# A change to a kernel

A Trainium2 kernel in raw Bass. Each change is traced through the code before it is run; then its result is given, and at the end why.

## The inputs

From the reference program:

~~~python
D_MODEL = 1024
BATCH = 1
SEQ = 1024
DEPTH = 2
GLA_HEADS = 4
GLA_DK = 64
GLA_DV = 128
GLA_GATE_RANK = 16
GLA_TAU = 16.0
GLA_CHUNK = 64
MLA_HEADS = 4
MLA_NOPE = 128
MLA_ROPE = 64
MLA_V = 128
MLA_Q_RANK = 256
MLA_KV_RANK = 128
ROPE_THETA = 10000.0
ATTN_BLOCK = 128
D_GLA = GLA_HEADS * GLA_DV
D_MLA = MLA_HEADS * MLA_V
D_MIX = D_GLA + D_MLA
D_FF = 4 * D_MODEL
N_MOD = 6
RMS_EPS = 1e-6
IN_SIZES = (GLA_HEADS * GLA_DK, GLA_HEADS * GLA_DK, D_GLA, D_GLA, GLA_GATE_RANK,
            MLA_Q_RANK, MLA_KV_RANK, MLA_ROPE)
D_IN = sum(IN_SIZES)
DEPTH_2 = 1
HEAD_DIM = 64
D_ATTN = D_MODEL // 2
N_HEADS = D_ATTN // HEAD_DIM
DILATED_GROUPS = ((128, 1), (512, 4), (2048, 16))
N_GROUPS = len(DILATED_GROUPS)
N_QKV = 3 * N_GROUPS * N_HEADS * HEAD_DIM
D_HYENA = D_MODEL // 2
HYENA_ORDER = 2
FILTER_EMB = 33
FILTER_WIDTH = 64
DECAY_TARGET = 1e-2
FAST_DECAY_PCT = 0.3
SLOW_DECAY_PCT = 1.5
N_IN = N_QKV + D_ATTN + 3 * D_HYENA + D_HYENA + 2 * D_MODEL
LN_EPS = 1e-5
def setup_inputs(seed=0):
    out = dict(first_inputs(seed))
    for name, value in second_inputs(seed + 1).items():
        if name != "x":
            out[name + "_2"] = value
    return out
def setup_inputs(seed=0):
    import zlib
    import numpy as np
    out = dict(_drawn_inputs(seed))
    spreads = {}
    factors = {'gla_out_norm': 7.305,
     'q_a_norm': 8.0,
     'kv_a_norm': 8.0,
     'q_norm_nope': 8.0,
     'k_norm_nope': 8.0,
     'q_norm_rope': 8.0,
     'k_norm_rope': 8.0,
     'b_ada_2': 54.908,
     'b_in_2': 64.0,
     'conv_b_2': 64.0,
     'filt_freq_2': 13.216,
     'filt_bias_2': 25.211,
     'w_proj_attn_2': 10.452,
     'b_out_2': 64.0,
     'ln_b_2': 5.907,
     'filt_b2_2': 2.941,
     'filt_b3_2': 4.241}
    for name, (base, spread) in spreads.items():
        noise = np.random.default_rng([zlib.crc32(name.encode()), seed]).standard_normal(out[name].shape)
        drawn = base * np.exp(spread * noise) if base else spread * noise
        out[name] = __import__('jax').numpy.asarray(drawn.astype(out[name].dtype))
    for name, factor in factors.items():
        out[name] = (out[name] * factor).astype(out[name].dtype)
    return out
~~~

## The kernel

This version passes the check below. Parts that the changes do not touch are left out, as marked.

~~~python
import math
from contextlib import ExitStack
from dataclasses import dataclass
import numpy as np
import concourse.bass as bass
from concourse import mybir
from concourse.alu_op_type import AluOpType as ALU
F = mybir.dt.float32
R = mybir.dt.float32r
I32 = mybir.dt.int32
U8 = mybir.dt.uint8
ACT = mybir.ActivationFunctionType
AX = mybir.AxisListType
P = 128
HP = 64
S = 1024
# ... lines 17 to 29 left out
HALF = (slice(0, HS), slice(HS, S))
# ... lines 31 to 34 left out
    at = 0
# ... lines 36 to 61 left out
class Signal:
    every = []
    def __init__(self, sem):
        self.sem, self.n, self.at = sem, 0, {}
        Signal.every.append(self)
    def next(self, *event, by=1):
        self.n += by
        self.at[event] = self.n
        return self.sem, by
    def __getitem__(self, event):
        event = event if isinstance(event, tuple) else (event,)
# ... lines 73 to 84 left out
def in_order(*parts):
    live = [[next(p), i, p] for i, p in enumerate(parts)]
    while live:
        first = min(live, key=lambda x: x[:2])
        first[0] = next(first[2], None)
        if first[0] is None:
            live.remove(first)
TILE = 11.3
# ... lines 93 to 100 left out
def first_tile(at, step=2.4):
    return lambda k: at + step * k
def second_tile(at, step=2.4):
# ... lines 104 to 122 left out
def mlp_at(l, q):
    return norm_at(l, 1) + FIRST + TILE * q
def mlp_end(l, q):
    return mlp_at(l, 0) + 18.4 if q == 0 else mlp_at(l, q + 1)
SECOND = mlp_at(1, 64)
# ... lines 128 to 148 left out
    return HYENA + ORDER * o + SPECTRUM * (2 * m + cs)
def inverse_at(o, par, j):
    return HYENA + ORDER * o + 8 * SPECTRUM + 0.5 + TILE / 2 * (4 * par + j)
# ... lines 152 to 163 stand in the diff
    plan = [(("dft", cs, m), filter_tick(cs, m, 0)) for cs in range(2) for m in range(4)]
    for l in range(DEPTH):
        plan += [(("win", l, m), win_at(l, i) if i != 1 else win_at(l, 0) + 18.4) for i, m in enumerate(WIN_ORDER)]
        plan += [(("wout", l, part, m), wout_at(l, part, 2 * m)) for part in range(2) for m in range(4)]
        for g in range(4):
            plan += [(("up", l, g * 8 + m), mlp_at(l, 16 * g + m) if g or m != 1 else mlp_end(l, 0)) for m in range(8)]
            plan += [(("down", l, g * 8 + m), mlp_at(l, 16 * g + 8 + m)) for m in range(8)]
    plan += [(("win2", tile), project_at(p) if p != 1 else project_end(0, 1)) for p, tile in enumerate(PROJECTED)]
    plan += [(("win2", 36 + n), rest_at(n)) for n in range(20)]
    for o in range(2):
# ... lines 174 to 180 stand in the diff
    q += [(0, j, gla_at(0, 0) + 20 + 5.4 * (j - 16)) for j in range(16, 48)]
    q += [(1, j, mlp_at(0, j) + 4) for j in range(48)]
    q += [(2, j, mlp_at(1, 2 * j) + 4) for j in range(24)]
    return q
WEIGHTS = weight_plan()
TILE_OF = {}
# ... lines 187 to 189 left out
class Memory:
    def __init__(self, nc, top):
# ... lines 192 to 194 left out
        self.X = sb(top, "X", [P, 8, S])
# ... lines 196 to 201 left out
        self.ident, self.ones, self.onesbd, self.rotm = (self.const[:, i, :] for i in range(4))
# ... lines 203 to 207 left out
        self.rstat = sb(top, "rstat", [P, 24])
# ... lines 209 to 234 left out
        with ExitStack() as mix:
# ... lines 236 to 243 left out
            with ExitStack() as c:
                hi, lo = sb(c, "hi1", [P, 8, S], R), sb(c, "lo1", [P, 8, S], R)
# ... lines 246 to 272 left out
        with ExitStack() as c:
            hi, lo = sb(c, "hi2", [P, 8, S], R), sb(c, "lo2", [P, 8, S], R)
            with ExitStack() as c2:
                zq, rs = sb(c2, "zq2", [P, 4, S]), sb(c2, "rs2", [P, S])
# ... lines 277 to 321 left out
def build(nc, D, out):
    Signal.every.clear()
    top = ExitStack()
    with top:
        m = Memory(nc, top)
        def signal(name):
            return Signal(top.enter_context(nc.semaphore(name)))
        PS, X, raw, WH, WL, QK, VT = m.PS, m.X, m.raw, m.WH, m.WL, m.QK, m.VT
        ident, ones, vecs, mod, mod1 = m.ident, m.ones, m.vecs, m.mod, m.mod1
        bank = [PS[:, b, :] for b in range(8)]
        MODS = [mod[:, 0:48], mod[:, 48:96], mod[:, 96:120]]
        t_eps, t_ln_eps = m.col[:, 0:1], m.col[:, 1:2]
        def vc(name, i=0, rows=slice(0, P)):
            c = VCOLS[name] + i
            return vecs[rows, c:c + 1]
# ... lines 337 to 344 left out
        W_HI, W_LO, W_MM = signal("weights_high"), signal("weights_low"), signal("weights_multiplied")
        ADA_IN = [signal("ada_loaded_0"), signal("ada_loaded_1")]
        ADA_DOT, ADA_OK = signal("ada_dotted"), signal("modulation_ready")
# ... lines 348 to 358 left out
        NO_PE, NO_ACT, NO_DVE = signal("norm_pe"), signal("norm_act"), signal("norm_dve")
# ... lines 360 to 362 left out
        GL_PE, GL_ACT, GL_DVE = signal("gla_pe"), signal("gla_act"), signal("gla_dve")
        GL_WG, GL_POOL = signal("gla_gate_loaded"), signal("gla_pool")
        ML_PE, ML_ACT, ML_DVE = signal("mla_pe"), signal("mla_act"), signal("mla_dve")
        ML_W, ML_WKV, ML_ROPE = signal("mla_query_loaded"), signal("mla_key_value_loaded"), signal("mla_rope_loaded")
# ... lines 367 to 373 stand in the diff
        HY_PE, HY_ACT, HY_DVE = signal("hyena_pe"), signal("hyena_act"), signal("hyena_dve")
        W_TABLE, FBIAS_IN = signal("table_low"), signal("filter_bias_loaded")
        CB_IN = [signal("spectrum_loaded_0"), signal("spectrum_loaded_1")]
        R_IN = [signal("gates_loaded_0"), signal("gates_loaded_1")]
        MG_PE, MG_ACT, MG_DVE = signal("merge_pe"), signal("merge_act"), signal("merge_dve")
        XB_IN, XB2_IN = signal("x_back"), [signal("x_back_2_0"), signal("x_back_2_1")]
        FO_ACT, FO_DVE = signal("wout2_act"), signal("wout2_dve")
        FN_ACT, FN_DVE, OUT = signal("final_act"), signal("final_dve"), signal("out_stored")
        SPARE = m.const[:, :, :].rearrange("p a b -> p (a b)")
        def spare_pe(pe, b, n, x=SPARE):
            for _ in range(n):
                pe.matmul(bank[b], x[:, 0:P], x, start=True, stop=True)
        def spare_norm_pe(pe, l, part):
# ... lines 387 to 389 left out
            elif l:
                pe.wait_ge(*UP_DVE["x", 0, 3, 6])
            else:
                pe.wait_ge(*FI_DVE["sum", (1, 3), 1])
# ... lines 394 to 449 left out
        def ada_pool(pool):
# ... lines 451 to 508 left out
        def setup_pool(pool):
            yield 0.0
            pool.memset(m.ft[:, 0, :], 1.0).then_inc(*FE_POOL.next("ones"))
# ... lines 512 to 679 left out
        def filters_pool(pool):
            for cs, nt, at in FILTER_TICKS:
                yield FILTERS + 12 + at + 3
                pool.wait_ge(*FI_ACT["high", (cs, nt, 1)])
                pool.tensor_tensor(m.hl[:, nt, 1, :], m.ft[:, (2 * nt + 1) % 4, :], m.hh[:, nt, 1, :].bitcast(F),
                                   ALU.subtract).then_inc(*FI_POOL.next("low", (cs, nt, 1)))
# ... lines 686 to 818 left out
                dve.tensor_tensor(y, y, t, ALU.mult).then_inc(*NO_DVE.next("rs", l, part, hf))
# ... lines 820 to 872 left out
        def gemm_by_halves_pe(pe, j, at, hi, lo, b, free, step=1.4):
# ... lines 874 to 885 left out
        def gemm_pe(pe, j, at, hi, lo, b, first, free, step=1.4):
# ... lines 887 to 901 left out
        def half_done(j, hf):
            return W_MM[j] if hf else W_MM[j, "first half"]
# ... lines 904 to 912 left out
            def free(hf):
                if i > 1:
                    pe.wait_ge(*WI_ACT["evac", l, WIN_ORDER[i - 1 if i > 2 else 0], hf])
                elif l:
                    pe.wait_ge(*UP_DVE["x", 0, 3, 6 + i])
                else:
                    pe.wait_ge(*FI_DVE["sum", (1, 3), 1])
# ... lines 920 to 1294 left out
                    dve.tensor_tensor(x, x, m.vf[:, hd, HALF[hf]], ALU.mult).then_inc(*GL_DVE.next("gated", l, 2 * pr + hd, hf))
# ... lines 1296 to 1794 left out
        def mlp_tiles_pe(pe, l, tiles):
            hi, lo = m.norm2[:2]
            for q in tiles:
                g, up, n, j = mlp_key(l, q)
                at = first_tile(mlp_at(l, 0)) if q == 0 else second_tile(mlp_at(l, 0)) if q == 1 else mlp_at(l, q)
                def first(k, hf):
# ... lines 1801 to 1804 left out
                def free(hf):
                    if q > 1:
                        pe.wait_ge(*mlp_left(l, q - 2, hf))
                    elif q == 0:
                        pe.wait_ge(*WO_DVE["x", l, 7])
                    elif hf:
                        pe.wait_ge(*bank_left(l, mla_units(l)[0][0][-1]))
                    else:
                        pe.wait_ge(*AT_ACT["turned", l, 3, 3])
# ... lines 1814 to 1844 left out
        def mlp_dve(dve, l):
            for q in range(64):
# ... lines 1847 to 1849 left out
                if up:
# ... lines 1851 to 1857 left out
                    for hf in range(2):
                        yield at + 0.6 + 0.3 * hf
                        dve.wait_ge(*UP_ACT["high", l, g, n, hf])
                        dve.tensor_tensor(m.al[:, n, HALF[hf]], m.rl[:, hf, :], m.ah[:, n, HALF[hf]].bitcast(F),
                                          ALU.subtract).then_inc(*UP_DVE.next("low", l, g, n, hf))
# ... lines 1863 to 1866 left out
                dve.wait_ge(*(UP_DVE["x", l, g - 1, n] if g else WO_DVE["x", l, n]))
                for hf in range(2):
                    if l and q == 63:
                        yield at + 0.2 - (0 if hf else TILE / 2)
                    dve.wait_ge(*half_done(j, hf))
# ... lines 1872 to 1875 left out
                for hf in range(2 if g == 3 and l == 0 and 0 < n < 7 else 0):
                    yield at + 0.6 + 0.3 * hf
                    acc = m.rl[:, hf, :]
                    dve.wait_ge(*UP_ACT["square", l, n, hf])
                    if n > 1:
                        dve.wait_ge(*UP_DVE["squares", l, n - 1, hf])
                    dve.tensor_tensor(acc, acc, m.sq1[:, :], ALU.add).then_inc(*UP_DVE.next("squares", l, n, hf))
# ... lines 1883 to 1894 left out
        LAYER = [Layer(SECOND, [m.Yb[:, i, :] for i in range(4)] + [m.X2[:, i, :] for i in range(4)], m.cond[:, :], halves_of_rl,
                       m.adab[:, 0, :], m.adab[:, 1, :], m.lmean[:, :], m.lrs[:, :], [m.ltmp[:, i, :] for i in range(2)], 4),
# ... lines 1897 to 1914 stand in the diff
                yield L.at + 0.1 + 2.9 * hf
                pe.wait_ge(*LS_DVE["sums", w, 7, hf])
                if hf == 0:
                    pe.wait_ge(*LS_ACT["shift", w])
                pe.matmul(bank[L.bank + hf], ones[:, :], L.sums[:, HALF[hf]], start=True, stop=True).then_inc(
# ... lines 1920 to 1941 stand in the diff
                act.activation(L.square if n else L.squares, L.d[n], ACT.Square, bias=0.0).then_inc(
# ... lines 1943 to 1964 stand in the diff
                act.activation(y, y, ACT.Exp, bias=0.0, scale=-0.5).then_inc(*ACT_OWN.next())
                act.wait_ge(*ACT_OWN.now())
                act.activation(a, y, ACT.Square, bias=0.0).then_inc(*LS_ACT.next("again", w, hf))
        def layer_dve(dve, w):
            L = LAYER[w]
# ... lines 1970 to 1999 stand in the diff
                    dve.tensor_tensor(L.squares[:, cs], L.squares[:, cs], L.square[:, cs], ALU.add).then_inc(
# ... lines 2001 to 2016 stand in the diff
                dve.wait_ge(*DVE_OWN.now())
# ... lines 2018 to 2035 stand in the diff
            for i in range(8):
                yield SECOND + 0.2 * i
                sp.wait_ge(*UP_DVE["x", 1, 3, i])
                sp.dma_start(D["sp_x"][i], X[:, i, :]).then_inc(*X_SAVED.next(2, by=16))
        def second_dve(dve):
# ... lines 2041 to 2049 stand in the diff
                dve.wait_ge(*LS_DVE["centred", 0, 0, hf])
                if hf == 0:
                    dve.wait_ge(*ADA_OK[2, 24])
                d = L.d[0][:, HALF[hf]]
                dve.scalar_tensor_tensor(out=d, in0=d, scalar=mod1[:, 0:1], in1=L.rs[:, HALF[hf]], op0=ALU.mult,
                                         op1=ALU.mult).then_inc(*NO_DVE.next("scaled", 2, 0, hf))
            for i in range(1, 9):
# ... lines 2057 to 2063 stand in the diff
                                             op1=ALU.mult).then_inc(*NO_DVE.next("scaled", 2, i))
                b = i - 1
                for hf in range(1 if b else 2):
                    yield SECOND + (7.0 if b + hf == 0 else 9.0 if b == 0 else 11 + CENTRED * (i - 1))
                    cs, event = (slice(0, S), (2, b)) if b else (HALF[hf], (2, b, hf))
                    dve.wait_ge(*NO_ACT["high", event])
                    dve.scalar_tensor_tensor(out=m.lo3[:, b, cs], in0=L.d[b][:, cs], scalar=m2[:, b:b + 1],
                                             in1=m.hi3[:, b, cs].bitcast(F), op0=ALU.add, op1=ALU.subtract).then_inc(
                        *NO_DVE.next("low", *event))
                NO_DVE.at["low", 2, b] = NO_DVE.n
        def second_act(act):
            d = LAYER[0].d
            for hf in range(2):
                yield SECOND + 6.9 + 1.5 * hf
                act.wait_ge(*NO_DVE["scaled", 2, 0, hf])
                act.activation(m.hi3[:, 0, HALF[hf]], d[0][:, HALF[hf]], ACT.Identity, bias=m2[:, 0:1]).then_inc(
                    *NO_ACT.next("high", (2, 0, hf)))
            for i in range(1, 8):
                yield SECOND + 10.7 + CENTRED * (i - 1)
                act.wait_ge(*NO_DVE["scaled", 2, i])
                act.activation(m.hi3[:, i, :], d[i], ACT.Identity, bias=m2[:, i:i + 1]).then_inc(*NO_ACT.next("high", (2, i)))
# ... lines 2085 to 2098 left out
        def project_tiles_pe(pe, tiles):
            for p in tiles:
                def first(k, hf):
                    pe.wait_ge(*(NO_DVE["low", 2, k] if k else NO_DVE["low", 2, 0, hf]))
                def free(hf):
                    if p > 1:
                        pe.wait_ge(*PJ_ACT[p - 1 if p > 2 else 0, hf])
                    else:
                        pe.wait_ge(*UP_DVE["x", 1, 3, 6 + p])
# ... lines 2108 to 2312 left out
                    dve.tensor_tensor(MB[q], MB[q], DN, ALU.subtract).then_inc(*DA_DVE.next("less", u, q))
# ... lines 2314 to 2404 left out
                def free(hf):
                    if n > 1:
                        pe.wait_ge(*(RE_ACT["padded", n - 2, hf] if 4 <= n - 2 < 16 else RE_DVE["gated", n - 2, hf]))
                    elif n:
                        pe.wait_ge(*DA_DVE["scored", BLOCKS - 2])
                    else:
                        pe.wait_ge(*PJ_ACT[51, hf])
# ... lines 2412 to 2576 left out
                        dve.tensor_tensor(m.zc[:, cs, 1, :], a, b, ALU.subtract).then_inc(*HY_DVE.next("sum", o, mt, cs))
        def product_at(o, mt):
            return spectrum_end(o, mt, 1) + (5 if mt == 3 else 2)
        def product_pool(pool):
            for o in range(2):
                for mt in range(4):
                    n = 4 * o + mt
                    yield product_at(*((o, mt - 2) if mt > 1 else (0, mt + 2))) + 10 if n > 1 else HYENA - 0.2
                    if n > 1:
                        pool.wait_ge(*HY_DVE["multiplied", (o, mt - 2) if mt > 1 else (0, mt + 2)])
                    else:
                        for i in range(2):
                            pool.wait_ge(*FS_OUT[i][1, 3])
                        pool.wait_ge(*W_MM[TILE_OF["win2", 55][0]])
                    pool.dma_start(m.cb[:, mt % 2], D["sp_c"][o, mt]).then_inc(*CB_IN[mt % 2].next(n, by=16))
# ... lines 2592 to 2629 left out
        def inverse_act(act):
            for o in range(2):
                for par in range(2):
                    for j in range(4):
                        for k8 in (j, 4 + j):
                            yield spread_inverse_at(o, par, j) + 0.7 * (k8 > 3) - 0.7
                            act.wait_ge(*HY_DVE["product", (o, j)])
                            if par:
                                act.wait_ge(*W_MM[idft_tile(o, 0, j)])
                            else:
                                act.wait_ge(*W_MM[TILE_OF["dft", 1, 3][1 + o], k8])
                            act.activation(m.zh[:, k8, :], m.Yf[:, k8, par, :], ACT.Copy).then_inc(
                                *HY_ACT.next("spread", o, par, k8))
        def spread_inverse_dve(dve):
            for o in range(2):
                for par in range(2):
                    for j in range(4):
                        for k8 in (j, 4 + j):
                            yield (inverse_at(o, 0, 0) - 7.7 if par + j == 0 else spread_inverse_at(o, par, j)) + 0.1 * (k8 > 3)
                            dve.wait_ge(*HY_ACT["spread", o, par, k8])
                            dve.tensor_tensor(m.zl[:, k8, :], m.Yf[:, k8, par, :], m.zh[:, k8, :].bitcast(F),
                                              ALU.subtract).then_inc(*HY_DVE.next("spread", o, par, k8))
        def inverse_dve(dve):
            for o in range(2):
                for par in range(2):
                    for ct in range(4):
                        yield inverse_at(o, par, 4) + 0.75 * ct
                        zp = X[:, ct, par::2]
                        gp = X[:, 4 + ct, par::2] if o == 0 else X2[:, ct, par::2]
                        if ct == 0:
                            dve.wait_ge(*W_MM[idft_tile(o, par, 3)])
                            dve.wait_ge(*RE_DVE["gate", 19, 1])
                        dve.tensor_tensor(zp, bank[inverse_bank(o, par, ct)], gp, ALU.mult).then_inc(
                            *HY_DVE.next("filtered", o, par, ct))
        def inverse_pe(pe):
            for o in range(2):
                for par in range(2):
                    for j in range(4):
                        t = idft_tile(o, par, j)
                        wh, wl = weight_tile(t, 2)
# ... lines 2670 to 2703 left out
        def merge_act(act):
# ... lines 2705 to 2721 left out
        def merged_parts(i):
            return (m.hi5, m.lo5) if i < 4 else (m.hi4, m.lo4)
        def merged_act(act):
            for i in range(8):
                yield merged_at(i)
                act.wait_ge(*MG_DVE["merged", i])
                if i < 4:
                    act.wait_ge(*HY_DVE["filtered", 1, 1, 3])
                    act.wait_ge(*W_MM[idft_tile(1, 1, 3)])
                else:
                    act.wait_ge(*W_MM[TILE_OF["proj", 7][0]])
                act.activation(merged_parts(i)[0][:, i, :], X[:, i, :], ACT.Copy).then_inc(*MG_ACT.next("high", 1, i))
        def merge_pe(pe):
            for mt in range(8):
                j = TILE_OF["proj", mt][0]
                wh, wl = weight_tile(j)
# ... lines 2738 to 2752 left out
                mm.then_inc(*W_MM.next(j))
        def merge_dve(dve):
            for i in range(8):
                yield MERGE + (-4 + 0.9 * i if i < 4 else 3.2 + 1.2 * (i - 4))
                dve.wait_ge(*MG_ACT["high", 0, i])
                dve.tensor_tensor(m.lo4[:, i, :], Yb[:, i, :] if i < 4 else X[:, i - 4, :], m.hi4[:, i, :].bitcast(F),
                                  ALU.subtract).then_inc(*MG_DVE.next("low", 0, i))
            for mt in range(8):
                yield proj_at(mt + 1) + 0.2
                b0 = 4 * ((mt + 1) % 2)
                dve.wait_ge(*W_MM[TILE_OF["proj", mt][0]])
# ... lines 2764 to 2768 left out
                dve.wait_ge(*MG_DVE["gated", mt, 1])
                dve.tensor_tensor(X[:, mt, :], R_SLOT[mt % 2][:, 0, :], R_SLOT[mt % 2][:, 1, :], ALU.add).then_inc(
                    *MG_DVE.next("merged", mt))
        def merged_dve(dve):
            for i in range(8):
                hi, lo = merged_parts(i)
                yield merged_at(i) + 1
                dve.wait_ge(*MG_ACT["high", 1, i])
                if i < 4:
                    dve.wait_ge(*MG_DVE["low", 0, 3])
                dve.tensor_tensor(lo[:, i, :], X[:, i, :], hi[:, i, :].bitcast(F), ALU.subtract).then_inc(
                    *MG_DVE.next("low", 1, i))
        def wout2_sp(sp):
            for i in range(8):
                yield merged_at(i) + 2
                if i == 0:
                    sp.wait_ge(*X_SAVED[2])
# ... lines 2786 to 2867 stand in the diff
        def sp_program(sp):
            in_order(weights_sp(sp), setup_sp(sp), filter_spectra_sp(sp), rope_sp(sp), *per_layer(win_sp, sp),
                     *per_layer(gla_sp, sp), *per_layer(mla_sp, sp), *per_layer(wout_sp, sp),
# ... lines 2871 to 2877 left out
        def pe_program(pe):
            in_order(setup_pe(pe), filters_pe(pe), filter_spectra_pe(pe), *norms(norm_pe, pe), *norms(spare_norm_pe, pe), *[win_tile_pe(pe, l, 0) for l in range(DEPTH)], *per_layer(win_pe, pe),
                     *per_layer(win_values_pe, pe), *per_layer(gla_decays_pe, pe), *per_layer(gla_levels_pe, pe),
# ... lines 2881 to 2887 stand in the diff
                     *per_layer(gla_decays_dve, dve), *per_layer(gla_levels_dve, dve), *per_layer(gla_states_dve, dve), *per_layer(gla_exponents_dve, dve),
# ... lines 2889 to 2895 stand in the diff
                     *per_layer(gla_decays_act, act), *per_layer(gla_outputs_act, act), *per_layer(gla_squares_act, act),
# ... lines 2897 to 2905 stand in the diff
            program(COUNT)
        for s in Signal.every:
# ... lines 2908 to 2916 left out
    part, power = np.frexp(table)
# ... lines 2918 to 3027 left out
    d["wout2"] = tiles(x["w_out_2"][0])
# ... lines 3029 to 3050 left out
~~~

## The check

Each version is built for the chip and then run in the instruction-level simulator with its race detector on. The run must end, and the outputs must be finite and agree with the reference within bounds. A version can fail by a data race, a semaphore race, a deadlock, NaN or inf, wrong values, a read of memory that it has not written, or a refusal by the build. The simulator fills memory that was never written with NaN and refuses most reads of bytes that still belong to an earlier tile. The race detector takes semaphore waits and drains, with what follows from them, as order. Queue order serves between TensorE's matmuls and transposes, except in the row-tile case below; on another engine it does not order a compute instruction's write after an earlier compute instruction's read, whatever the distance. It also counts as data races, when nothing orders them, two engines on one PSUM bank and 32-partition quadrant, reads included; two matmuls from different row tiles of one tiling mode into one bank and quadrant; and two Pool instructions in which different Q7 cores both read or both write the same 16 partitions, the cores being counted from each operand's start partition. A wait on an engine's compute instruction covers its earlier compute instructions. Most reads of SBUF or PSUM bytes last written under another tensor's name are refused, padding included.

## Change 1, to the kernel above

~~~diff
--- before.py
+++ after.py
@@ -152,12 +152,11 @@
 MERGE = inverse_at(1, 1, 4)
 def proj_at(m):
     return MERGE + 0.3 + TILE * m
-def wout2_at(n):
-    return proj_at(8) + 0.5 + TILE * n
-FINAL = wout2_at(8)
-def shifted_at(w, n):
-    end = wout2_at(n + 1) if w else mlp_at(1, 57 + n)
-    return end + (8 if n == 0 else 2.5)
+def wout2_at(hf, n):
+    return proj_at(8) + 0.5 + TILE / 2 * (8 * hf + n)
+FINAL = wout2_at(2, 0)
+def shifted_at(n):
+    return mlp_at(1, 57 + n) + (8 if n == 0 else 2.5)
 PROJECTED = [t for u in range(12) for t in (4 * (u % 3) + u // 3, 12 + 4 * (u % 3) + u // 3, 24 + 4 * (u % 3) + u // 3, 56 + u)]
 PROJECTED += range(68, 72)
 def weight_plan():
@@ -174,7 +173,7 @@
         plan += [(("dft", cs, m), spectrum_at(o, m, cs)) for m in range(4) for cs in range(2)]
         plan += [(("idft", 4 * par + j), inverse_at(o, par, j)) for par in range(2) for j in range(4)]
     plan += [(("proj", m), proj_at(m)) for m in range(8)]
-    plan += [(("wout2", m), wout2_at(m)) for m in range(8)]
+    plan += [(("wout2", n), wout2_at(hf, n)) for hf in range(2) for n in range(8)]
     return plan
 def ada_plan():
     q = [(0, 8 * (j % 2) + j // 2, FILTERS + (28 + 4 * j if j < 6 else 70 + 3.8 * (j - 6))) for j in range(16)]
@@ -367,7 +366,7 @@
         AT_PE, AT_ACT, AT_DVE = signal("attend_pe"), signal("attend_act"), signal("attend_dve")
         WO_ACT, WO_DVE = signal("wout_act"), signal("wout_dve")
         UP_ACT, UP_DVE = signal("mlp_act"), signal("mlp_dve")
-        LS_PE, LS_ACT, LS_DVE = signal("ln_pe"), signal("ln_act"), signal("ln_dve")
+        LS_PE, LS_ACT, LS_DVE, LS_POOL = signal("ln_pe"), signal("ln_act"), signal("ln_dve"), signal("ln_pool")
         DI_IN, PJ_ACT, GH_OUT = signal("dist_loaded"), signal("project_act"), [signal("gate_stored_0"), signal("gate_stored_1")]
         DA_PE, DA_ACT, DA_DVE = signal("dilated_pe"), signal("dilated_act"), signal("dilated_dve")
         RE_ACT, RE_DVE = signal("rest_act"), signal("rest_dve")
@@ -1897,18 +1896,16 @@
                  Layer(FINAL, [X[:, i, :] for i in range(8)], m.X2[:, 0, :], m.X2[:, 1, :], m.X2[:, 2, :], m.X2[:, 3, :],
                        m.fmean[:, :], m.frs[:, :], [m.ftmp[:, i, :] for i in range(2)], 0)]
         def layer_input(e, w, n, hf):
-            e.wait_ge(*(FO_DVE["x", n, hf] if w else UP_DVE["x", 1, 3, n, hf]))
-        def last_less(w, hf):
-            return FO_DVE["x", 7, hf] if w else LS_DVE["less", 0, 7, hf]
+            e.wait_ge(*UP_DVE["x", 1, 3, n, hf])
         def two_banks(b):
             return PS[:, b:b + 2, :]
         def layer_pe(pe, w):
             L = LAYER[w]
-            yield shifted_at(w, 0) - 5
+            yield shifted_at(0) - 5
             for hf in range(2):
                 layer_input(pe, w, 0, hf)
                 if hf == 0:
-                    pe.wait_ge(*(MG_DVE["gated", 7, 1] if w else NO_DVE["rs", 1, 1]))
+                    pe.wait_ge(*NO_DVE["rs", 1, 1])
                 mm = pe.matmul(bank[L.bank + hf], ones[:, :], X[:, 0, HALF[hf]], start=True, stop=True)
             mm.then_inc(*LS_PE.next("shift", w))
             for hf in range(2):
@@ -1920,22 +1917,19 @@
                     *LS_PE.next("sum", w, hf))
                 yield L.at + 1.1 + 2.9 * hf
                 pe.wait_ge(*LS_DVE["squares", w, 7, hf])
-                if w == 0:
-                    pe.wait_ge(*AT_ACT[("out" if hf else "exp"), 1, 3, 4])
+                pe.wait_ge(*AT_ACT[("out" if hf else "exp"), 1, 3, 4])
                 pe.matmul(bank[L.bank + 2 + hf], ones[:, :], L.squares[:, HALF[hf]], start=True, stop=True).then_inc(
                     *LS_PE.next("squares", w, hf))
-            if w == 0:
-                pe.wait_ge(*UP_DVE["x", 1, 3, 6])
-                spare_pe(pe, 0, 4)
+            pe.wait_ge(*UP_DVE["x", 1, 3, 6])
+            spare_pe(pe, 0, 4)
         def layer_act(act, w):
             L = LAYER[w]
-            yield shifted_at(w, 0) - 2
+            yield shifted_at(0) - 2
             act.wait_ge(*LS_PE["shift", w])
-            if w == 0:
-                act.wait_ge(*ADA_DOT[119])
+            act.wait_ge(*ADA_DOT[119])
             act.activation(halves(L.shift), two_banks(L.bank), ACT.Copy, scale=1.0 / P).then_inc(*LS_ACT.next("shift", w))
             for n in range(7):
-                yield shifted_at(w, n) + 1.3
+                yield shifted_at(n) + 1.3
                 act.wait_ge(*LS_DVE["less", w, n])
                 if n > 1:
                     act.wait_ge(*LS_DVE["squares", w, n - 1])
@@ -1943,22 +1937,26 @@
                     *LS_ACT.next("square", w, n))
             for hf in range(2):
                 yield L.at + (1.7 if hf else -4.0)
-                act.wait_ge(*last_less(w, hf))
+                act.wait_ge(*LS_DVE["less", w, 7, hf])
                 if hf == 0:
                     act.wait_ge(*LS_DVE["squares", w, 6])
                 act.activation(L.square[:, HALF[hf]], L.d[7][:, HALF[hf]], ACT.Square, bias=0.0).then_inc(
                     *LS_ACT.next("square", w, 7, hf))
+        def stats_at(w, hf):
+            if w == 0:
+                return SECOND
+            return FINAL + 1.6 if hf else wout2_at(1, 0) + 4
         def layer_stats_act(act, w):
             L = LAYER[w]
-            yield L.at - 2.5
+            yield stats_at(w, 0) - 2.5
             act.preload_act_table_set(EXPLN)
             for hf in range(2):
                 a, v, y = L.tmp[0][:, HALF[hf]], L.tmp[1][:, HALF[hf]], L.rs[:, HALF[hf]]
-                yield L.at + 1.0 + 2.3 * hf
+                yield stats_at(w, hf) + 1.0 + (0 if w else 2.3) * hf
                 act.wait_ge(*LS_PE["sum", w, hf])
                 act.activation(a, bank[L.bank + hf], ACT.Square, bias=0.0, scale=1.0 / S).then_inc(*LS_ACT.next("mean square", w, hf))
                 act.activation(L.mean[:, HALF[hf]], bank[L.bank + hf], ACT.Copy, scale=1.0 / S).then_inc(*LS_ACT.next("mean", w, hf))
-                yield L.at + 3.9 + 2.0 * hf
+                yield stats_at(w, hf) + 3.9 + (0 if w else 2.0) * hf
                 act.wait_ge(*LS_DVE["variance", w, hf])
                 act.activation(y, v, ACT.Ln, bias=t_ln_eps).then_inc(*ACT_OWN.next())
                 act.wait_ge(*ACT_OWN.now())
@@ -1970,30 +1968,22 @@
             for n in range(8):
                 for hf in range(1 if n < 7 else 2):
                     cs, event = (HALF[hf], (w, n, hf)) if n == 7 else (slice(0, S), (w, n))
-                    yield shifted_at(w, n) if n < 7 else L.at + (0.9 if hf else -4.8)
+                    yield shifted_at(n) if n < 7 else L.at + (0.9 if hf else -4.8)
                     for h in (range(2) if n < 7 else (hf,)):
                         layer_input(dve, w, n, h)
-                    if w and n == 7:
-                        dve.tensor_tensor(L.sums[:, cs], L.sums[:, cs], L.d[n][:, cs], ALU.add).then_inc(
-                            *LS_DVE.next("sums", *event))
-                        yield L.at + (2.3 if hf else -3.0)
-                        dve.wait_ge(*LS_ACT["square", w, 7, hf])
-                        dve.tensor_tensor(L.squares[:, cs], L.squares[:, cs], L.square[:, cs], ALU.add).then_inc(
-                            *LS_DVE.next("squares", *event))
-                        continue
                     dve.wait_ge(*LS_ACT["shift", w])
-                    if w == n == 0:
+                    if n == 0:
                         dve.wait_ge(*W_MM[mlp_key(1, 55)[3]])
                     dve.tensor_tensor(L.d[n][:, cs], X[:, n, cs], L.shift[:, cs], ALU.subtract).then_inc(
                         *LS_DVE.next("less", *event))
                     if n == 0:
                         continue
                     dve.wait_ge(*LS_DVE.now())
-                    if w == 0 and n == 1:
+                    if n == 1:
                         dve.wait_ge(*UP_DVE["low", 1, 3, 7, 1])
                     was = L.d[0] if n == 1 else L.sums
                     dve.tensor_tensor(L.sums[:, cs], was[:, cs], L.d[n][:, cs], ALU.add).then_inc(*LS_DVE.next("sums", *event))
-                    yield shifted_at(w, n) + 3 if n < 7 else L.at + (2.3 if hf else -3.0)
+                    yield shifted_at(n) + 3 if n < 7 else L.at + (2.3 if hf else -3.0)
                     dve.wait_ge(*LS_ACT[("square",) + event])
                     if n > 1:
                         dve.wait_ge(*LS_DVE["squares", w, n - 1] if n < 7 else LS_DVE["squares", w, 6])
@@ -2001,16 +1991,16 @@
                         *LS_DVE.next("squares", *event))
         def layer_stats_dve(dve, w):
             L = LAYER[w]
-            for hf in range(2):
+            def variance(hf):
                 a, v, y = L.tmp[0][:, HALF[hf]], L.tmp[1][:, HALF[hf]], L.rs[:, HALF[hf]]
-                yield L.at + 1.5 + 2.1 * hf
+                yield stats_at(w, hf) + 1.5 + (0 if w else 2.1) * hf
                 dve.wait_ge(*LS_PE["squares", w, hf])
                 dve.wait_ge(*LS_ACT["mean square", w, hf])
                 dve.scalar_tensor_tensor(out=v, in0=bank[L.bank + 2 + hf], scalar=1.0 / S, in1=a, op0=ALU.mult,
                                          op1=ALU.subtract).then_inc(*LS_DVE.next("variance", w, hf))
-            for hf in range(2):
+            def root(hf):
                 a, v, y = L.tmp[0][:, HALF[hf]], L.tmp[1][:, HALF[hf]], L.rs[:, HALF[hf]]
-                yield L.at + 5.7 + 1.5 * hf
+                yield stats_at(w, hf) + 5.7 + (0 if w else 1.5) * hf
                 dve.wait_ge(*LS_ACT["again", w, hf])
                 dve.scalar_tensor_tensor(out=a, in0=v, scalar=LN_EPS, in1=a, op0=ALU.add, op1=ALU.mult).then_inc(
                     *DVE_OWN.next())
@@ -2018,18 +2008,21 @@
                 dve.tensor_scalar(a, a, -0.5, 1.5, ALU.mult, ALU.add).then_inc(*DVE_OWN.next())
                 dve.wait_ge(*DVE_OWN.now())
                 dve.tensor_tensor(y, y, a, ALU.mult).then_inc(*LS_DVE.next("rs", w, hf))
-        def centre_dve(dve, w, i, hf=None):
-            L = LAYER[w]
+            for part, hf in ((variance, 0), (root, 0), (variance, 1), (root, 1)) if w else \
+                    ((variance, 0), (variance, 1), (root, 0), (root, 1)):
+                yield from part(hf)
+        def centre_dve(dve, i, hf=None):
+            L = LAYER[0]
             cs = slice(0, S) if hf is None else HALF[hf]
             for h in range(2) if hf is None else (hf,):
-                dve.wait_ge(*LS_ACT["mean", w, h])
+                dve.wait_ge(*LS_ACT["mean", 0, h])
             if i == 7:
                 for h in range(2):
-                    dve.wait_ge(*LS_ACT["square", w, 7, h])
+                    dve.wait_ge(*LS_ACT["square", 0, 7, h])
             else:
-                dve.wait_ge(*LS_ACT["square", w, i])
+                dve.wait_ge(*LS_ACT["square", 0, i])
             dve.tensor_tensor(L.d[i][:, cs], L.d[i][:, cs], L.mean[:, cs], ALU.subtract).then_inc(
-                *LS_DVE.next("centred", w, i, *(() if hf is None else (hf,))))
+                *LS_DVE.next("centred", 0, i, *(() if hf is None else (hf,))))
         Yb, X2 = m.Yb, m.X2
         m2 = MODS[2]
         def second_sp(sp):
@@ -2041,9 +2034,9 @@
             L = LAYER[0]
             for hf in range(2):
                 yield SECOND + 3.4 + 1.2 * hf
-                centre_dve(dve, 0, 0, hf)
+                centre_dve(dve, 0, hf)
             yield SECOND + 6.8
-            centre_dve(dve, 0, 1)
+            centre_dve(dve, 1)
             for hf in range(2):
                 yield SECOND + 6.3 + 1.5 * hf
                 dve.wait_ge(*LS_DVE["rs", 0, hf])
@@ -2057,7 +2050,7 @@
                 if i < 8:
                     if i > 1:
                         yield SECOND + 8 + CENTRED * (i - 1)
-                        centre_dve(dve, 0, i)
+                        centre_dve(dve, i)
                     yield SECOND + 9.4 + CENTRED * (i - 1)
                     dve.wait_ge(*LS_DVE["centred", 0, i])
                     dve.scalar_tensor_tensor(out=L.d[i], in0=L.d[i], scalar=mod1[:, i:i + 1], in1=L.rs, op0=ALU.mult,
@@ -2786,82 +2779,153 @@
                 sp.wait_ge(*MG_DVE["low", 1, i])
                 sp.dma_start(X[:, i, :], D["sp_x"][i]).then_inc(*XB2_IN[i // 4].next(0, by=16))
         def wout2_pe(pe):
-            for n in range(8):
-                def free(hf):
-                    pe.wait_ge(*(FO_DVE["x", n - 2, hf] if n > 1 else MG_DVE["gated", 6, 1]))
-                j, b = TILE_OF["wout2", n][0], 4 + 2 * (n % 2)
+            order = [(0, 0, k) for k in range(6)] + [(0, 1, k) for k in range(6)]
+            order += [(0, n, k) for n in range(2) for k in (6, 7)]
+            order += [(hf, n, k) for hf in range(2) for n in range(8) for k in range(8) if hf or n > 1]
+            for x, (hf, n, k) in enumerate(order):
+                i, j = 8 * hf + n, TILE_OF["wout2", n][hf]
                 wh, wl = weight_tile(j)
-                order = [(k, hf) for hf in range(2) for k in range(8)] if n == 7 else \
-                        [(k, hf) for k in range(8) for hf in range(2)]
-                for x, (k, hf) in enumerate(order):
-                    hi, lo = merged_parts(k)
-                    yield wout2_at(n) + 0.7 * x
+                hi, lo = merged_parts(k)
+                b = bank[4 + i % 4]
+                yield wout2_at(0, 0) + TILE / 16 * x
+                if k == 0:
+                    pe.wait_ge(*W_LO[j])
+                    pe.wait_ge(*(FO_DVE["x", (i - 4) % 8, (i - 4) // 8] if i > 3 else MG_DVE["gated", 6, 1]))
+                if i == 0:
+                    pe.wait_ge(*MG_DVE["low", 1, k])
+                for w, r in ((wh, hi), (wh, lo), (wl, hi)):
+                    mm = pe.matmul(b, w[:, k, :], r[:, k, HALF[hf]], start=k == 0 and w is wh and r is hi,
+                                   stop=k == 7 and w is wl)
+                if k == 7:
+                    mm.then_inc(*W_MM.next(j))
+        BIAS = m.rstat[:, 0:8]
+        def last_at(hf, n):
+            return wout2_at(hf, n + 1) + (4.4 if hf == n == 0 else 0.2)
+        def last_less(n, hf):
+            return FO_DVE["x", n, hf] if n > 1 else LS_DVE["less", 1, n, hf]
+        def last_norm_pe(pe):
+            L = LAYER[1]
+            for hf in range(2):
+                yield wout2_at(hf, 2) + (2.9 if hf == 0 else -2.9)
+                pe.wait_ge(*FO_DVE["x", 0, hf])
+                pe.wait_ge(*MG_DVE["gated", 7, 1])
+                pe.matmul(bank[hf], ones[:, :], X[:, 0, HALF[hf]], start=True, stop=True).then_inc(*LS_PE.next("shift", 1, hf))
+                for x, (what, b) in enumerate((("sum", hf), ("squares", 2 + hf))):
+                    yield stats_at(1, hf) + (0.2 + 0.8 * x if hf else 0.1 + 0.1 * x)
+                    pe.wait_ge(*LS_DVE["squares" if x else "sums", 1, 7, hf])
                     if x == 0:
-                        pe.wait_ge(*W_LO[j])
-                    if n == 0:
-                        pe.wait_ge(*MG_DVE["low", 1, k])
-                    if k == 0:
-                        free(hf)
-                    for w, r in ((wh, hi), (wh, lo), (wl, hi)):
-                        mm = pe.matmul(bank[b + hf], w[:, k, :], r[:, k, HALF[hf]], start=k == 0 and w is wh and r is hi,
-                                       stop=k == 7 and w is wl)
-                    if k == 7:
-                        mm.then_inc(*W_MM.next(*((j,) if hf else (j, "first half"))))
-        BIAS = m.rstat[:, 0:8]
+                        pe.wait_ge(*LS_ACT["shift", 1, hf])
+                    pe.matmul(bank[b], ones[:, :], (L.squares if x else L.sums)[:, HALF[hf]], start=True, stop=True).then_inc(
+                        *LS_PE.next(what, 1, hf))
         def wout2_act(act):
             for n in range(8):
-                yield wout2_at(n if n else 1) + (3 if n else -1)
+                yield wout2_at(0, n) + 2
                 act.wait_ge(*XB2_IN[n // 4][0])
                 if n == 0:
                     act.wait_ge(*FO_DVE["bias"])
                 act.activation(X[:, n, :], X[:, n, :], ACT.Identity, bias=BIAS[:, n:n + 1], scale=ALPHA).then_inc(
                     *FO_ACT.next("residual", n))
+        def last_squares_act(act):
+            L = LAYER[1]
+            for hf in range(2):
+                yield wout2_at(hf, 2) + (3.9 if hf == 0 else -1.9)
+                act.wait_ge(*LS_PE["shift", 1, hf])
+                act.activation(L.shift[:, HALF[hf]], bank[hf], ACT.Copy, scale=1.0 / P).then_inc(*LS_ACT.next("shift", 1, hf))
+                for n in range(8):
+                    yield last_at(hf, max(n, 2 - hf) if n < 2 else n) + (0.9 if n > 1 else 2.0)
+                    act.wait_ge(*last_less(n, hf))
+                    if n > 1:
+                        act.wait_ge(*LS_POOL["squares", n - 1, hf])
+                    act.activation((L.square if n else L.squares)[:, HALF[hf]], X[:, n, HALF[hf]], ACT.Square, bias=0.0).then_inc(
+                        *LS_ACT.next("square", 1, n, hf))
+        def last_sums_pool(pool):
+            L = LAYER[1]
+            for hf in range(2):
+                for n in range(1, 7):
+                    yield last_at(hf, n) + 0.9
+                    if n == 1:
+                        pool.wait_ge(*last_less(0, hf))
+                    else:
+                        pool.wait_ge(*LS_POOL["sums", n - 1, hf])
+                    pool.wait_ge(*last_less(n, hf))
+                    was = X[:, 0, HALF[hf]] if n == 1 else L.sums[:, HALF[hf]]
+                    pool.tensor_tensor(L.sums[:, HALF[hf]], was, X[:, n, HALF[hf]], ALU.add).then_inc(
+                        *LS_POOL.next("sums", n, hf))
+                    yield last_at(hf, n) + 2.4
+                    pool.wait_ge(*LS_ACT["square", 1, n, hf])
+                    if n > 1:
+                        pool.wait_ge(*LS_POOL["squares", n - 1, hf])
+                    pool.tensor_tensor(L.squares[:, HALF[hf]], L.squares[:, HALF[hf]], L.square[:, HALF[hf]], ALU.add).then_inc(
+                        *LS_POOL.next("squares", n, hf))
         def wout2_dve(dve):
+            L = LAYER[1]
             yield proj_at(7)
             dve.wait_ge(*ADA_OK[2, 24])
             dve.tensor_tensor(BIAS, vecs[:, VCOLS["b_out"]:VCOLS["b_out"] + 8], m2[:, 16:24], ALU.mult).then_inc(
                 *FO_DVE.next("bias"))
-            for n in range(8):
-                if n == 7:
-                    yield wout2_at(7) + 4.8
-                    dve.wait_ge(*FO_ACT["residual", 7])
-                    dve.wait_ge(*LS_ACT["shift", 1])
-                    dve.tensor_tensor(X[:, 7, :], X[:, 7, :], LAYER[1].shift, ALU.subtract).then_inc(*FO_DVE.next("shifted"))
-                    dve.wait_ge(*FO_DVE["shifted"])
-                for hf in range(2):
-                    yield wout2_at(n + 1) + 0.2 - (TILE / 2 if n == 7 and hf == 0 else 0)
-                    dve.wait_ge(*FO_ACT["residual", n])
-                    dve.wait_ge(*half_done(TILE_OF["wout2", n][0], hf))
+            for hf in range(2):
+                for n in range(8):
                     x = X[:, n, HALF[hf]]
-                    dve.scalar_tensor_tensor(out=x, in0=bank[4 + 2 * (n % 2) + hf], scalar=m2[:, 16 + n:17 + n], in1=x,
+                    if n > 1:
+                        yield wout2_at(hf, n) + 4.0
+                        dve.wait_ge(*FO_ACT["residual", n])
+                        dve.wait_ge(*LS_ACT["shift", 1, hf])
+                        dve.tensor_tensor(x, x, L.shift[:, HALF[hf]], ALU.subtract).then_inc(*FO_DVE.next("shifted", n, hf))
+                    yield last_at(hf, n)
+                    dve.wait_ge(*(FO_DVE["shifted", n, hf] if n > 1 else FO_ACT["residual", n]))
+                    dve.wait_ge(*W_MM[TILE_OF["wout2", n][hf]])
+                    dve.scalar_tensor_tensor(out=x, in0=bank[4 + (8 * hf + n) % 4], scalar=m2[:, 16 + n:17 + n], in1=x,
                                              op0=ALU.mult, op1=ALU.add).then_inc(*FO_DVE.next("x", n, hf))
+                    if n == 1:
+                        for i in range(2):
+                            yield wout2_at(hf, 2) + (5.0 if hf == 0 else 1.0) + 0.1 * i
+                            dve.wait_ge(*LS_ACT["shift", 1, hf])
+                            dve.wait_ge(*FO_DVE["x", i, hf])
+                            y = X[:, i, HALF[hf]]
+                            dve.tensor_tensor(y, y, L.shift[:, HALF[hf]], ALU.subtract).then_inc(*LS_DVE.next("less", 1, i, hf))
+                yield last_at(hf, 7) + 0.8
+                dve.wait_ge(*LS_POOL["sums", 6, hf])
+                dve.wait_ge(*FO_DVE["x", 7, hf])
+                dve.tensor_tensor(L.sums[:, HALF[hf]], L.sums[:, HALF[hf]], X[:, 7, HALF[hf]], ALU.add).then_inc(
+                    *LS_DVE.next("sums", 1, 7, hf))
+                dve.wait_ge(*LS_POOL["squares", 6, hf])
+                dve.wait_ge(*LS_ACT["square", 1, 7, hf])
+                dve.tensor_tensor(L.squares[:, HALF[hf]], L.squares[:, HALF[hf]], L.square[:, HALF[hf]], ALU.add).then_inc(
+                    *LS_DVE.next("squares", 1, 7, hf))
+        def final_at(hf, i):
+            return FINAL + 9.0 + 1.4 * i if hf else wout2_at(1, 3) + 3.5 * i
+        def final_centre_dve(dve):
+            L = LAYER[1]
+            for hf in range(2):
+                for i in range(8):
+                    yield FINAL + (5.2 + 0.1 * i if i < 3 else 8.4 + 1.4 * (i - 3)) if hf else final_at(0, i)
+                    dve.wait_ge(*LS_ACT["mean", 1, hf])
+                    dve.wait_ge(*LS_ACT["square", 1, i, hf])
+                    x = X[:, i, HALF[hf]]
+                    dve.tensor_tensor(x, x, L.mean[:, HALF[hf]], ALU.subtract).then_inc(*LS_DVE.next("centred", 1, i, hf))
         def final_dve(dve):
-            for i in range(8):
-                yield FINAL + (4 + i if i < 3 else 5 + 2.5 * i)
-                centre_dve(dve, 1, i)
-        def final_scale_dve(dve):
             L = LAYER[1]
-            for i in range(8):
-                yield FINAL + 10 + 2.5 * i
-                for hf in range(2):
+            for hf in range(2):
+                for i in range(8):
+                    yield final_at(hf, i) + 0.7
                     dve.wait_ge(*LS_DVE["rs", 1, hf])
-                dve.wait_ge(*LS_DVE["centred", 1, i])
-                for cs in HALF if i == 7 else (slice(0, S),):
-                    dve.scalar_tensor_tensor(out=L.d[i][:, cs], in0=L.d[i][:, cs], scalar=vc("ln_g", i), in1=L.rs[:, cs],
-                                             op0=ALU.mult, op1=ALU.mult).then_inc(*FN_DVE.next(i, cs.start))
+                    dve.wait_ge(*LS_DVE["centred", 1, i, hf])
+                    x = X[:, i, HALF[hf]]
+                    dve.scalar_tensor_tensor(out=x, in0=x, scalar=vc("ln_g", i), in1=L.rs[:, HALF[hf]], op0=ALU.mult,
+                                             op1=ALU.mult).then_inc(*FN_DVE.next(i, hf))
         def final_act(act):
-            for i in range(8):
-                yield FINAL + 11.5 + 2.5 * i
-                for cs in HALF if i == 7 else (slice(0, S),):
-                    act.wait_ge(*FN_DVE[i, cs.start])
-                    act.activation(X[:, i, cs], X[:, i, cs], ACT.Identity, bias=vc("ln_b", i)).then_inc(
-                        *FN_ACT.next(i, cs.start))
+            for hf in range(2):
+                for i in range(8):
+                    yield final_at(hf, i) + 1.5
+                    act.wait_ge(*FN_DVE[i, hf])
+                    x = X[:, i, HALF[hf]]
+                    act.activation(x, x, ACT.Identity, bias=vc("ln_b", i)).then_inc(*FN_ACT.next(i, hf))
         def final_sp(sp):
-            for i in range(8):
-                yield FINAL + 13 + 2.5 * i
-                for cs in HALF if i == 7 else (slice(0, S),):
-                    sp.wait_ge(*FN_ACT[i, cs.start])
-                    sp.dma_start(out[i * P:(i + 1) * P, cs], X[:, i, cs]).then_inc(*OUT.next(0, by=16))
+            for hf in range(2):
+                for i in range(8):
+                    yield final_at(hf, i) + 2.3
+                    sp.wait_ge(*FN_ACT[i, hf])
+                    sp.dma_start(out[i * P:(i + 1) * P, HALF[hf]], X[:, i, HALF[hf]]).then_inc(*OUT.next(0, by=16))
             sp.wait_ge(*OUT[0])
         def per_layer(part, engine):
             return [part(engine, l) for l in range(DEPTH)]
@@ -2881,7 +2945,7 @@
                      *per_layer(gla_outputs_pe, pe), *lanes(mla_pe, pe),
                      *blocks(attend_pe, pe), *per_layer(wout_pe, pe), *per_layer(mlp_first_pe, pe), *per_layer(mlp_pe, pe), layer_pe(pe, 0),
                      project_first_pe(pe), project_pe(pe), dilated_values_pe(pe), dilated_pe(pe), dilated_spread_pe(pe), rest_pe(pe), turned_pe(pe), spectrum_pe(pe), inverse_pe(pe),
-                     merge_pe(pe), wout2_pe(pe), layer_pe(pe, 1))
+                     merge_pe(pe), wout2_pe(pe), last_norm_pe(pe))
         def dve_program(dve):
             in_order(weights_dve(dve), ada_dve(dve), setup_dve(dve), setup_weights_dve(dve), setup_cond_dve(dve), filters_dve(dve), filter_spectra_dve(dve),
                      first_squares_dve(dve), *norms(norm_dve, dve), *per_layer(win_dve, dve), rope_dve(dve),
@@ -2889,7 +2953,7 @@
                      *per_layer(gla_normed_dve, dve), *lanes(mla_dve, dve),
                      *blocks(attend_dve, dve), *per_layer(wout_dve, dve), *per_layer(wout_sums_dve, dve), *per_layer(mlp_dve, dve), layer_dve(dve, 0), layer_stats_dve(dve, 0),
                      second_dve(dve), dilated_dve(dve), dilated_sums_dve(dve), rest_dve(dve), turned_dve(dve), spectrum_dve(dve), product_dve(dve),
-                     spread_inverse_dve(dve), inverse_dve(dve), merge_dve(dve), merged_dve(dve), wout2_dve(dve), layer_dve(dve, 1), layer_stats_dve(dve, 1), final_dve(dve), final_scale_dve(dve))
+                     spread_inverse_dve(dve), inverse_dve(dve), merge_dve(dve), merged_dve(dve), wout2_dve(dve), layer_stats_dve(dve, 1), final_centre_dve(dve), final_dve(dve))
         def act_program(act):
             in_order(weights_act(act), setup_act(act), setup_weights_act(act), filters_act(act), filter_spectra_act(act), first_squares_act(act),
                      *norms(norm_act, act), *per_layer(win_act, act), rope_act(act), *per_layer(mixer_table, act),
@@ -2897,9 +2961,9 @@
                      *per_layer(gla_spread_act, act), *per_layer(gla_gates_act, act), *lanes(mla_act, act),
                      *blocks(attend_act, act), *per_layer(wout_act, act), *per_layer(mlp_act, act), layer_act(act, 0), layer_stats_act(act, 0),
                      second_act(act), project_act(act), dilated_values_act(act), dilated_act(act), dilated_spread_act(act), rest_act(act), turned_act(act),
-                     spectrum_act(act), inverse_act(act), merge_act(act), merged_act(act), wout2_act(act), layer_act(act, 1), layer_stats_act(act, 1), final_act(act))
+                     spectrum_act(act), inverse_act(act), merge_act(act), merged_act(act), wout2_act(act), last_squares_act(act), layer_stats_act(act, 1), final_act(act))
         def pool_program(pool):
-            in_order(ada_pool(pool), setup_pool(pool), filters_pool(pool), *per_layer(gla_pool, pool), product_pool(pool))
+            in_order(ada_pool(pool), setup_pool(pool), filters_pool(pool), *per_layer(gla_pool, pool), product_pool(pool), last_sums_pool(pool))
         programs = (sp_program, pe_program, dve_program, act_program, pool_program)
         COUNT.counting = True
         for program in programs:
~~~

### Trace

1. Hunks in order.
- `wout2_at(hf, n)` steps `TILE / 2`; `FINAL = wout2_at(2, 0)`; `shifted_at(n)` loses `w`.
- The plan lists each `wout2` tile twice, hf 0 then hf 1.
- New semaphore `LS_POOL`.
- `layer_pe`, `layer_act`, `layer_dve` and `centre_dve` keep only layer 0.
- `stats_at` and the stats functions take separate half times; for w=1 the order is variance, root per half.
- `wout2_pe` runs 16 half tiles on banks 4 to 7.
- `last_norm_pe` uses banks 0 to 3.
- `last_squares_act`, `last_sums_pool`, a new `wout2_dve`, `final_centre_dve` and half-wise final functions touch X and X2 halves.
- The program lists change accordingly.

2. Weight plan. `TILE_OF["wout2", n][hf]` indexes a list of uses, as `TILE_OF["dft", 1, 3][1 + o]` already does. hf 0 comes first in the plan. `W_MM.next(j)` is issued once per tile, at k==7, and the printed waiters use `W_MM[...]` without "first half". The lines of `weights_*` are left out, so slot count and lead are unseen; the idft tiles already run at `TILE / 2`.

3. PE trips. With W = `wout2_at(0, 0)`: x=0..5 is (0,0,0..5) on bank 4, x=6..11 is (0,1,0..5) on bank 5, x=12,13 finish tile 0, 14,15 finish tile 1, x=16 starts (0,2,0) on bank 6, x=64 starts (1,0,0), x=127 is (1,7,7). Do two open groups clash? They are in different banks, so one `first_mm` does not clear the other's bits; the Trainium skill's PSUM page makes the zero region one bank. `start` is on the first of three matmuls at k=0, `stop` on the last at k=7.

4. Operands of those matmuls. Tile 0 waits `MG_DVE["low", 1, k]` for each k, including 6 and 7 before tile 1 reaches them. All later tiles follow on the same queue. `W_LO[j]` is waited at k==0.

5. Bank reuse. i=4 waits `FO_DVE["x", 0, 0]`, i=8 waits `("x", 4, 0)`, i=12 waits `("x", 0, 1)`, i=15 waits `("x", 3, 1)`. Each is the DVE read of that same bank, `4 + (8 * hf + n) % 4`. The first four wait `MG_DVE["gated", 6, 1]`; b0 for mt=6 is 4, so banks 4 to 7 are released. No conflict.

6. Banks 0 to 3. mt=7 has b0 = 0, and `last_norm_pe` waits `MG_DVE["gated", 7, 1]`. Shift of half hf goes to bank hf; ACT copies it out; the sum into that bank waits `LS_ACT["shift", 1, hf]`. Squares use bank 2+hf once. ACT reads bank hf only after `LS_PE["sum"...]`, DVE reads bank 2+hf after `LS_PE["squares"...]`. Half 1's PE writes touch bank 1 and 3 while half 0 is read from 0 and 2.

7. X rows 0 and 1. PE reads X[:,0] after `FO_DVE["x", 0, hf]`. Could "less" overwrite it early? It waits `LS_ACT["shift", 1, hf]`, which waited `LS_PE["shift", 1, hf]`. It also waits `FO_DVE["x", i, hf]`, so its same-engine read is ordered.

8. Rows 2 to 7. `shifted` waits the residual and the shift; `x` waits `shifted` and W_MM. The value is residual minus shift plus gate times product, the same algebra as rows 0 and 1 after "less". The residual, on the whole row, waits `XB2_IN[n // 4][0]` and the bias.

9. Sums on Pool. n=1 waits less 0 and less 1, writes X0+X1 to `L.sums`; n=2..6 wait their own predecessor; DVE adds row 7 after `LS_POOL["sums", 6, hf]` and `FO_DVE["x", 7, hf]`. All eight rows are counted. Operands are SBUF fp32 from partition 0, legal on GpSimd, each core on its own 16 partitions.

10. Squares. ACT n=0 writes `L.squares`, n=1 writes `L.square`; Pool n=1 waits `LS_ACT["square", 1, 1, hf]`, which covers n=0. Is `L.square` overwritten while Pool reads? ACT n>1 waits `LS_POOL["squares", n - 1, hf]`. Row 7 is added by DVE after `LS_POOL["squares", 6, hf]` and `LS_ACT["square", 1, 7, hf]`. Halves are disjoint columns. The earlier DVE reads of X2 in `inverse_dve` precede the FO_DVE increments that lead to these writes.

11. Centring overwrites X rows that Pool read, with no direct Pool wait. Does a chain exist? `LS_ACT["mean", 1, hf]` follows `LS_PE["sum"]`, which waits `LS_DVE["sums", 1, 7, hf]`, which waited `LS_POOL["sums", 6, hf]`; that covers Pool's earlier reads. ACT's read is closed by `LS_ACT["square", 1, i, hf]`. DVE's own read of row 7 is closed by the same chain through PE. Scale waits "rs" and "centred"; the bias waits `FN_DVE[i, hf]`; the store waits `FN_ACT[i, hf]`.

12. Stats halves. `a` is written by ACT, read by variance, then rewritten by "again" only after `LS_DVE["variance"]`. Root waits "again". Every DVE_OWN and ACT_OWN wait sits in the same segment as its increment, so interleaving cannot shift it. Layer 0 keeps its old order and times.

13. Queue order, half 0. DVE: x0 at W+10.05, x1 at 11.5, less 0 at 16.3, then shifted 2 (15.3, issued after), x2 at 17.15. PE's shift is at 14.2, after x=20, while i=4 begins at 22.6: x0 needs only x=13. ACT: shift at 15.2, squares 0 and 1 at 19.15, then square 2 needing Pool squares 1, which needs ACT square 1, already issued. No cycle.

14. Turn of the halves. DVE at 46.2 blocks for ACT square 7 (46.3), which needs x7 and Pool squares 6. PE at 49.3 blocks for the DVE sums before x=70, so `W_MM` of (1,0) comes after. Would ACT wait for that W_MM before 46.3? Only a weight conversion for a much later tile could; its lines are left out, and that tile's plan time is about 56. No printed line makes the cycle.

15. Half 1. Variance 0 at 50.7 precedes x(0,1) at 51.05; PE shift 1 at 53.6; ACT Ln at 53.1 needs only variance 0; root 0 at 54.9; less at 57.5 after ACT shift at 54.6. Half 0 centring runs from 62.15 to 86.65. The last sums fall at FINAL+1.0, ACT square at 1.1, PE sum at 1.8, Ln at 5.5, root at 7.3, scaling from 9.7. Each waits only on earlier items, except that the squares sum at FINAL+1.0 waits for the ACT square at 1.1, which itself needs only x7 and Pool squares 6.

16. Early writes. `fmean`, `frs` and `ftmp` are now written while half 1 still multiplies hi4, lo4, hi5 and lo5; before, they followed all matmuls. Their placement is in left-out lines, so an overlap cannot be checked. X2 was already written during the old wout2 tiles.

17. Events. `LS_DVE["less", 0, 7, hf]`, `LS_PE["sum", 1, hf]` and `LS_ACT["mean square", 1, hf]` are all produced. `OUT[0]` is the last of 16 stores, 256.

18. Weighing. The riskiest new access is centring over rows Pool has read, closed by `pool`'s sums through `dve.wait_ge(*LS_POOL["sums", 6, hf])`. What remains is the unseen placement of the statistics tensors (a race) and the unseen weight lead (a deadlock). The forecast is a pass.

Verdict before the run: it passes the check (chance of passing: 76 in 100).

### Result

The version passed the check.

## Why change 1 passed

A near version deadlocked:

~~~text
DeadlockException: Deadlock detected!
simulate(): machine quiescent with 28 timeline(s) still parked — deadlock:
  core 0 I-1264: parked on SemWait { wait: SyncWait { sync_type: semaphore, id: 192, ant_name: Some("merge_dve"), wait_mode: sem_ge_imm, wait_value: Some(40), wait_reg: None }, receive_overhead_ns: 0 }
  core 0 I-20905: parked on SemWait { wait: SyncWait { sync_type: semaphore, id: 192, ant_name: Some("merge_dve"), wait_mode: sem_ge_imm, wait_value: Some(40), wait_reg: None }, receive_overhead_ns: 29 }
[cut]
~~~

From that version to this one:

~~~diff
--- before.py
+++ after.py
@@ -1992,5 +1992,5 @@
         def layer_stats_dve(dve, w):
             L = LAYER[w]
-            for hf in range(2):
+            def variance(hf):
                 a, v, y = L.tmp[0][:, HALF[hf]], L.tmp[1][:, HALF[hf]], L.rs[:, HALF[hf]]
                 yield stats_at(w, hf) + 1.5 + (0 if w else 2.1) * hf
@@ -1999,5 +1999,5 @@
                 dve.scalar_tensor_tensor(out=v, in0=bank[L.bank + 2 + hf], scalar=1.0 / S, in1=a, op0=ALU.mult,
                                          op1=ALU.subtract).then_inc(*LS_DVE.next("variance", w, hf))
-            for hf in range(2):
+            def root(hf):
                 a, v, y = L.tmp[0][:, HALF[hf]], L.tmp[1][:, HALF[hf]], L.rs[:, HALF[hf]]
                 yield stats_at(w, hf) + 5.7 + (0 if w else 1.5) * hf
@@ -2009,4 +2009,7 @@
                 dve.wait_ge(*DVE_OWN.now())
                 dve.tensor_tensor(y, y, a, ALU.mult).then_inc(*LS_DVE.next("rs", w, hf))
+            for part, hf in ((variance, 0), (root, 0), (variance, 1), (root, 1)) if w else \
+                    ((variance, 0), (variance, 1), (root, 0), (root, 1)):
+                yield from part(hf)
         def centre_dve(dve, i, hf=None):
             L = LAYER[0]
@@ -2798,5 +2801,5 @@
         BIAS = m.rstat[:, 0:8]
         def last_at(hf, n):
-            return wout2_at(hf, n + 1) + 0.2
+            return wout2_at(hf, n + 1) + (4.4 if hf == n == 0 else 0.2)
         def last_less(n, hf):
             return FO_DVE["x", n, hf] if n > 1 else LS_DVE["less", 1, n, hf]
~~~

The easiest place to break was DVE's own queue where tile 0 of half 0 is evacuated. Tile 0 ends with k=7, and `pe.wait_ge(*MG_DVE["low", 1, k])` makes PE wait for a value that `merged_dve` computes on DVE. If `("x", 0, 0)` is queued before that subtract, DVE waits for `W_MM` of tile 0, PE waits for "low" 1, 7, and "low" 1, 7 stands behind the wait. `last_at` with 4.4 queues x at 10.05 after `wout2_at(0, 0)`; the near version's 0.2 gives 5.85.

Its message shows two instructions parked on `merge_dve` at 40. Counting 8 low, 16 gated (two a tile, partly in left-out lines), 8 merged and 8 low, 40 is the last "low", 1, 7. The parked pair is likely PE's k=7 and `wout2_sp`'s wait.

A second order is kept by `(variance, 0), (root, 0), (variance, 1), (root, 1)`. With both variances first, root 0 is queued after variance 1 at `FINAL` + 3.1, while `final_dve` waits for "rs" of half 0 at 62.85, long before: DVE would wait on itself (not run alone).

The rule comes from the code: `in_order` fixes each queue by yield time, and a wait there blocks all behind it.

On a chip. No chip run of this version is shown, and a pass in the simulator leaves that open.

The trace in hindsight. Steps 13 to 15 checked queue order, and 15 put root 0 at 54.9, before half 0 centring at 62.15, with right times. Step 13 stops short: "x0 needs only x=13" is true, but x=13 itself waits for "low" 1, 7 on DVE, and step 13 never asks whether that subtract is queued before 10.05. `merged_at` is left out, so the printed lines alone do not place it; the near run and the pass do. Steps 2, 14 and 16 rested on left-out lines: slot lead, weight conversion and the placement of `fmean`, `frs` and `ftmp`. The simulator pass settles these for the check.

To carry over. When a change reorders matmuls so that a tile ends later, or splits a statistic by halves, check each engine queue built by yield time: no wait may stand before an instruction of the same engine that its fulfilment needs, through other engines too.
